# A change to a kernel

A Trainium2 kernel in Tile. Each change is traced through the code before it is run; then its result is given, and at the end why.

## The reference

~~~python
import math
import jax
import jax.numpy as jnp
from jax import lax
import numpy as np
D_MODEL = 1024
BATCH = 1
SEQ = 1024
DEPTH = 1
D_MIX = D_MODEL
D_CONV = D_MIX // 2
CONV_GROUPS = 8
D_GLA = D_MIX - D_CONV
GLA_HEADS = 4
HEAD_V = D_GLA // GLA_HEADS
HEAD_K = HEAD_V // 2
D_GLA_K = GLA_HEADS * HEAD_K
GATE_RANK = 16
GATE_NORMALIZER = 16.0
CHUNK = 64
D_FF = 2816
CONV_WIDTH = 3
EPS = 1e-6
SPLIT_SIZES = (D_CONV, D_CONV, D_CONV,
               D_GLA_K, D_GLA_K, D_GLA, D_GLA,
               GATE_RANK, GATE_RANK)
D_IN = sum(SPLIT_SIZES)
kernel_name = "hybrid_shortconv_gla_convffn_encoder"
def rmsnorm(x, g):
    xf = x.astype(jnp.float32)
    y = xf * lax.rsqrt(jnp.mean(xf * xf, axis=-1, keepdims=True) + EPS)
    return (y * g.astype(jnp.float32)).astype(x.dtype)
def dwconv3(x, w):
    xp = jnp.pad(x, ((0, 0), (1, 1), (0, 0)))
    return w[0] * xp[:, :-2] + w[1] * xp[:, 1:-1] + w[2] * xp[:, 2:]
def split_cols(p):
    idx, acc = [], 0
    for s in SPLIT_SIZES[:-1]:
        acc += s
        idx.append(acc)
    return jnp.split(p, idx, axis=-1)
def gla_chunked(q, k, v, log_a):
    b_, h_, L, dk = q.shape
    dv = v.shape[-1]
    n = L // CHUNK
    q = q.reshape(b_, h_, n, CHUNK, dk)
    k = k.reshape(b_, h_, n, CHUNK, dk)
    v = v.reshape(b_, h_, n, CHUNK, dv)
    cum = jnp.cumsum(log_a.reshape(b_, h_, n, CHUNK, dk), axis=3)
    cum_last = cum[:, :, :, -1:, :]
    q_in = q * jnp.exp(cum)
    k_in = k * jnp.exp(-cum)
    k_out = k * jnp.exp(cum_last - cum)
    mask = jnp.tril(jnp.ones((CHUNK, CHUNK), dtype=bool))
    scores = jnp.einsum('bhnid,bhnjd->bhnij', q_in, k_in)
    scores = jnp.where(mask, scores, 0.0)
    o_intra = jnp.einsum('bhnij,bhnje->bhnie', scores, v)
    kv = jnp.einsum('bhnjd,bhnje->bhnde', k_out, v)
    decay = jnp.exp(cum_last[:, :, :, 0, :])
    def step(state, inp):
        d_n, kv_n = inp
        return d_n[..., None] * state + kv_n, state
    _, s_prev = lax.scan(step, jnp.zeros((b_, h_, dk, dv), jnp.float32),
                         (jnp.moveaxis(decay, 2, 0), jnp.moveaxis(kv, 2, 0)))
    s_prev = jnp.moveaxis(s_prev, 0, 2)
    o_inter = jnp.einsum('bhnid,bhnde->bhnie', q_in, s_prev)
    return (o_intra + o_inter).reshape(b_, h_, L, dv)
def to_heads(t, d_head):
    b_, L, _ = t.shape
    return t.reshape(b_, L, -1, d_head).transpose(0, 2, 1, 3)
def gate_log_decay(lr, w_up, bias):
    pre = (lr @ w_up + bias).astype(jnp.float32)
    return jax.nn.log_sigmoid(pre) / GATE_NORMALIZER
def mixer(h, w_in, conv_a, gate_up_fwd, gate_bias_fwd, gate_up_bwd, gate_bias_bwd,
          gla_head_norm, w_out):
    p = h @ w_in
    gb, gc, gv, q, k, v, go, lr_f, lr_b = split_cols(p)
    y_a = gb * dwconv3(gc * gv, conv_a)
    la_f = gate_log_decay(lr_f, gate_up_fwd, gate_bias_fwd)
    la_b = gate_log_decay(lr_b, gate_up_bwd, gate_bias_bwd)
    qh = to_heads(q, HEAD_K).astype(jnp.float32) * (HEAD_K ** -0.5)
    kh = to_heads(k, HEAD_K).astype(jnp.float32)
    vh = to_heads(v, HEAD_V).astype(jnp.float32)
    af = to_heads(la_f, HEAD_K)
    ab = to_heads(la_b, HEAD_K)
    flip = lambda t: jnp.flip(t, axis=2)
    o_f = gla_chunked(qh, kh, vh, af)
    o_b = flip(gla_chunked(flip(qh), flip(kh), flip(vh), flip(ab)))
    o = o_f + o_b
    o = o * lax.rsqrt(jnp.mean(o * o, axis=-1, keepdims=True) + EPS) * gla_head_norm.astype(jnp.float32)
    b_, _, L, _ = o.shape
    o = o.transpose(0, 2, 1, 3).reshape(b_, L, D_GLA).astype(h.dtype)
    y_b = jax.nn.silu(go) * o
    y = jnp.concatenate([y_a, y_b], axis=-1)
    return y @ w_out
def conv_mlp(h, w_up, conv_w, w_down):
    u = dwconv3(h @ w_up, conv_w)
    gate, val = jnp.split(u, 2, axis=-1)
    return (jax.nn.silu(gate) * val) @ w_down
def setup_inputs(seed: int = 0) -> dict:
    key = jax.random.key(seed)
    ks = jax.random.split(key, 20)
    f32 = jnp.float32
    nrm = lambda k, shape, scale: jax.random.normal(k, shape, f32) * scale
    gain = lambda k, shape: 1.0 + 0.05 * jax.random.normal(k, shape, f32)
    return {
        "x": jax.random.normal(ks[0], (BATCH, SEQ, D_MODEL), f32),
        "norm_mix_pre": gain(ks[1], (DEPTH, D_MODEL)),
        "norm_mix_post": gain(ks[2], (DEPTH, D_MODEL)),
        "norm_ffn_pre": gain(ks[3], (DEPTH, D_MODEL)),
        "norm_ffn_post": gain(ks[4], (DEPTH, D_MODEL)),
        "w_in": nrm(ks[5], (DEPTH, D_MODEL, D_IN), D_MODEL ** -0.5),
        "conv_a": nrm(ks[6], (DEPTH, CONV_WIDTH, D_CONV), CONV_WIDTH ** -0.5),
        "gate_up_fwd": nrm(ks[7], (DEPTH, GATE_RANK, D_GLA_K), GATE_RANK ** -0.5),
        "gate_bias_fwd": nrm(ks[8], (DEPTH, D_GLA_K), 0.1),
        "gate_up_bwd": nrm(ks[9], (DEPTH, GATE_RANK, D_GLA_K), GATE_RANK ** -0.5),
        "gate_bias_bwd": nrm(ks[10], (DEPTH, D_GLA_K), 0.1),
        "gla_head_norm": gain(ks[11], (DEPTH, HEAD_V)),
        "w_out": nrm(ks[12], (DEPTH, D_MIX, D_MODEL), D_MIX ** -0.5),
        "w_up": nrm(ks[13], (DEPTH, D_MODEL, 2 * D_FF), D_MODEL ** -0.5),
        "conv_ffn": nrm(ks[14], (DEPTH, CONV_WIDTH, 2 * D_FF), CONV_WIDTH ** -0.5),
        "w_down": nrm(ks[15], (DEPTH, D_FF, D_MODEL), D_FF ** -0.5),
    }
def reference(x, norm_mix_pre, norm_mix_post, norm_ffn_pre, norm_ffn_post, w_in, conv_a,
              gate_up_fwd, gate_bias_fwd, gate_up_bwd, gate_bias_bwd, gla_head_norm,
              w_out, w_up, conv_ffn, w_down):
    for l in range(DEPTH):
        h = rmsnorm(x, norm_mix_pre[l])
        y = mixer(h, w_in[l], conv_a[l], gate_up_fwd[l], gate_bias_fwd[l], gate_up_bwd[l],
                  gate_bias_bwd[l], gla_head_norm[l], w_out[l])
        x = x + rmsnorm(y, norm_mix_post[l])
        h = rmsnorm(x, norm_ffn_pre[l])
        y = conv_mlp(h, w_up[l], conv_ffn[l], w_down[l])
        x = x + rmsnorm(y, norm_ffn_post[l])
    return x
_drawn_inputs = setup_inputs
def setup_inputs(seed=0):
    import zlib
    import numpy as np
    out = dict(_drawn_inputs(seed))
    spreads = {}
    factors = {'gate_bias_fwd': 4.621, 'gate_bias_bwd': 4.306}
    for name, (base, spread) in spreads.items():
        noise = np.random.default_rng([zlib.crc32(name.encode()), seed]).standard_normal(out[name].shape)
        drawn = base * np.exp(spread * noise) if base else spread * noise
        out[name] = jnp.asarray(drawn.astype(out[name].dtype))
    for name, factor in factors.items():
        out[name] = (out[name] * factor).astype(out[name].dtype)
    return out
~~~

## The kernel

This version passes the check below. Parts that the changes do not touch are left out, as marked.

~~~python
from contextlib import ExitStack
import concourse.bass as bass
import concourse.tile as tile
from concourse import mybir
from concourse.masks import make_identity
from concourse._compat import with_exitstack
F32 = mybir.dt.float32
F32R = mybir.dt.float32r
I32 = mybir.dt.int32
AF = mybir.ActivationFunctionType
ALU = mybir.AluOpType
PSUM = bass.MemoryType.PSUM
DRAM = bass.MemoryType.DRAM
P = 128
D = 1024
L = 1024
KT = D // P
NT = L // P
HALF = 512
HEADS = 4
DK = 64
DV = 128
CH = 64
NC = L // CH
RANK = 16
FF = 2816
NFC = FF // P
EPS = 1e-6
O_GB, O_GC, O_GV, O_Q, O_K, O_V, O_GO, O_LR = 0, 512, 1024, 1536, 1792, 2048, 2560, 3072
VR = 544
VH = VR // 2
NQ = NFC // 2
NG = -(-NFC // 4)
N_IDLE = 26
@with_exitstack
def kernel_body(
    ctx: ExitStack,
    tc: tile.TileContext,
    x: bass.AP,
    norm_mix_pre: bass.AP,
    norm_mix_post: bass.AP,
    norm_ffn_pre: bass.AP,
    norm_ffn_post: bass.AP,
    w_in: bass.AP,
    conv_a: bass.AP,
    gate_up_fwd: bass.AP,
    gate_bias_fwd: bass.AP,
    gate_up_bwd: bass.AP,
    gate_bias_bwd: bass.AP,
    gla_head_norm: bass.AP,
    w_out: bass.AP,
    w_up: bass.AP,
    conv_ffn: bass.AP,
    w_down: bass.AP,
    out: bass.AP,
):
    nc = tc.nc
    x = x[0]
    out = out[0]
    w_in = w_in[0].rearrange("(k p) n -> p k n", p=P)
    w_out = w_out[0]
    w_up = w_up[0].rearrange("(k p) n -> p k n", p=P)
    w_down = w_down[0]
    edge = ctx.enter_context(tc.tile_pool(name="edge", bufs=1, side="right"))
    edge.tile([P, 56], F32, tag="fill", name="fill_r")
    cpool = ctx.enter_context(tc.tile_pool(name="cpool", bufs=1))
    actp = ctx.enter_context(tc.tile_pool(name="actp", bufs=4))
    ypool = ctx.enter_context(tc.tile_pool(name="ypool", bufs=8))
    wpool = ctx.enter_context(tc.tile_pool(name="wpool", bufs=6))
    rawp = ctx.enter_context(tc.tile_pool(name="rawp", bufs=3))
    psp = ctx.enter_context(tc.tile_pool(name="psp", bufs=4, space=PSUM))
    dramp = ctx.enter_context(tc.tile_pool(name="dramp", bufs=8, space=DRAM))
    def ps_tile(name):
        return psp.tile([P, 1024], F32, tag="ps", name=name)
    def act_tile(name):
        return actp.tile([P, KT, HALF], F32R, tag="act", name=name)
    wu_d = dramp.tile([P, 4, 4, HALF], F32, tag="wud", name="wud", bufs=1)
    wu_p = {c: dramp.tile([P, 4, 4, P], F32, tag="wup", name=f"wup{c}", bufs=2) for c in (4, 5)}
    wd_d = [dramp.tile([P, 4, HALF], F32, tag="wdd", name=f"wdd{q}", bufs=NQ) for q in range(NQ)]
    def row_tile(name):
        return ypool.tile([P, D], F32, tag="y", name=name)
    def up_begin(k, tile, after):
        t = [tile(f"wu{k}{x}").rearrange("p (a n) -> p a n", a=2) for x in "gv"]
        for c, w in zip((0, FF), t):
            if after is not None:
                nc.gpsimd.tensor_copy(w[:, 0, 0:1], after)
            load = nc.gpsimd.dma_start(out=w, in_=w_up[:, k::4, c : c + HALF])
        loads.append(load)
        return t
    def block_sums(ag, av):
        nc.gpsimd.tensor_add(av[:, 1], av[:, 0], av[:, 1])
        nc.gpsimd.tensor_sub(av[:, 0], ag[:, 0], av[:, 0])
        nc.gpsimd.tensor_sub(ag[:, 0], av[:, 1], ag[:, 0])
        nc.gpsimd.tensor_sub(ag[:, 1], ag[:, 1], ag[:, 0])
    def up_end(k, ag, av):
        block_sums(ag, av)
        nc.gpsimd.dma_start(out=wu_d[:, 1:3, k, :], in_=av)
        nc.gpsimd.dma_start(out=wu_d[:, 0:4:3, k, :], in_=ag)
    def pair_begin(c, tile, after):
        t = [tile(f"wp{c}{x}") for x in "gv"]
        for o, w in zip((c, NFC + c), t):
            if after is not None:
                nc.gpsimd.tensor_copy(w[:, 0:1], after)
            v = w.rearrange("p (k n) -> p k n", n=P)
            for ks in (slice(0, 4), slice(4, KT)):
                load = nc.gpsimd.dma_start(out=v[:, ks], in_=w_up[:, ks, o * P : (o + 1) * P])
        loads.append(load)
        return [w.rearrange("p (a n) -> p a n", a=2) for w in t]
    def pair_end(c, ag, av):
        block_sums(ag, av)
        nc.gpsimd.dma_start(out=wu_p[c][:, 1:3].rearrange("p a k n -> p a (k n)"), in_=av)
        nc.gpsimd.dma_start(out=wu_p[c][:, 0:4:3].rearrange("p a k n -> p a (k n)"), in_=ag)
    def down_begin(q, tile, after):
        w1, w2 = (tile(f"wd{2 * q + i}r") for i in range(2))
        for i, w in enumerate((w1, w2)):
            if after is not None:
                nc.gpsimd.tensor_copy(w[:, 0:1], after)
            load = nc.gpsimd.dma_start(out=w, in_=w_down[(2 * q + i) * P : (2 * q + i + 1) * P, :])
        loads.append(load)
        return w1, w2
    def down_end(q, w1, w2):
        lo, hi = slice(0, HALF), slice(HALF, D)
        nc.gpsimd.tensor_sub(w1[:, lo], w1[:, hi], w1[:, lo])
        nc.gpsimd.tensor_sub(w1[:, hi], w2[:, hi], w1[:, hi])
        nc.gpsimd.tensor_sub(w2[:, hi], w2[:, hi], w1[:, lo])
        nc.gpsimd.tensor_sub(w2[:, lo], w2[:, lo], w2[:, hi])
        for i, w in enumerate((w1, w2)):
            nc.gpsimd.dma_start(out=wd_d[q][:, 2 * i : 2 * i + 2, :].rearrange("p a t -> p (a t)"), in_=w)
    def border_tile(name):
        return wpool.tile([P, D], F32R, tag="w", name=name).bitcast(F32)
    jobs = [(up_begin, up_end, i) for i in range(4)] + [(down_begin, down_end, q) for q in range(8)]
    jobs += [(pair_begin, pair_end, c) for c in (4, 5)] + [(down_begin, down_end, q) for q in range(8, NQ)]
    begun, loads = [], []
    def side(tile=row_tile, after=None, ahead=0):
        if jobs:
            begin, end, i = jobs.pop(0)
            begun.append((end, i, begin(i, tile, after)))
        while len(begun) > ahead:
            end, i, t = begun.pop(0)
            with tc.issue_after(loads[-1].ins) if ahead else ExitStack():
                end(i, *t)
    NPB = 21
    eps = cpool.tile([P, 1], F32, tag="eps", name="eps")
    prm = cpool.tile([P, P + NPB], F32, tag="prm", name="prm")
    ident = cpool.tile([P, P], F32, tag="ident", name="ident")
    make_identity(nc, ident)
    nc.vector.memset(eps, EPS)
    small = ctx.enter_context(tc.tile_pool(name="small", bufs=4))
    small.tile([P, 32], F32, tag="fill", name="fill_l", bufs=1)
    pinned = [False]
    def keep(ins):
        return tc.keep_in_program_order(ins) if pinned[0] else ins
    def rstd_of(ss, width, rest=None):
        n = ss.shape[1]
        v = small.tile([P, n], F32, tag=f"rv{n}", name="rv")
        a = small.tile([P, n], F32, tag=f"rs{n}", name="rs")
        t = small.tile([P, n], F32, tag=f"rt{n}", name="rt")
        bias = eps[:, 0:1] if rest is None else rest
        keep(nc.scalar.activation(a, ss, AF.Ln, bias=bias, scale=1.0 / width))
        keep(nc.vector.tensor_scalar(v, ss, 1.0 / width, bias, op0=ALU.mult, op1=ALU.add))
        keep(nc.scalar.activation(a, a, AF.Exp, scale=-0.5))
        if n == 1:
            keep(nc.vector.scalar_tensor_tensor(t, a, v[:, 0:1], a, op0=ALU.mult, op1=ALU.mult))
        else:
            nc.vector.tensor_mul(t, a, a)
            nc.vector.tensor_mul(t, t, v)
        keep(nc.vector.tensor_scalar(t, t, -0.5, 1.5, op0=ALU.mult, op1=ALU.add))
        keep(nc.vector.tensor_mul(a, a, t))
        return a
    def gain_tile(pool, g, name, bufs):
        t = pool.tile([P, D], F32, tag=name, name=name, bufs=bufs)
        nc.sync.dma_start(out=t, in_=g[0:1, :].broadcast_to([P, D]))
        return t
    def split_weight(raw, shape, name, pool=None, tag="w"):
        pool = pool or wpool
        hi = pool.tile(shape, F32R, tag=tag, name=name + "h")
        lo = pool.tile(shape, F32R, tag=tag, name=name + "l")
        nc.scalar.copy(hi, raw)
        nc.vector.tensor_sub(lo, raw, hi.bitcast(F32))
        return hi, lo
    def load_cols(pieces, name):
        n = sum(w for _, _, w in pieces)
        raw = rawp.tile([P, KT, n], F32, tag="raw", name=name + "r")
        o = 0
        for src, c0, w in pieces:
            nc.sync.dma_start(out=raw[:, :, o : o + w], in_=src[:, :, c0 : c0 + w])
            o += w
        return split_weight(raw, [P, KT, n], name)
    def act_table(name):
        tc.keep_in_program_order(nc.scalar.preload_act_table_set(name))
    def feature_chunk_halves(w, act, name, apart=False):
        wh, wl = w
        ps = ps_tile(name)
        for hf in range(2):
            if apart and hf:
                ps = ps_tile(name + "b")
            o = ps[:, hf * HALF : (hf + 1) * HALF]
            xh, xl = act[hf]
            for k in range(KT):
                keep(nc.tensor.matmul(o, wh[:, k, :], xh[:, k, :], start=(k == 0), stop=False))
                keep(nc.tensor.matmul(o, wh[:, k, :], xl[:, k, :], start=False, stop=False))
                keep(nc.tensor.matmul(o, wl[:, k, :], xh[:, k, :], start=False, stop=(k == KT - 1)))
                if k == KT // 2 - 1:
                    yield
            yield ps
    between = []
    def feature_chunk(w, act, name):
        wh, wl = w
        ps = ps_tile(name)
        o = [ps[:, hf * HALF : (hf + 1) * HALF] for hf in range(2)]
        for k in range(KT):
            for a, wt in ((0, wh), (1, wh), (0, wl)):
                for hf in range(2):
                    nc.tensor.matmul(o[hf], wt[:, k, :], act[hf][a][:, k, :], start=(k == 0 and wt is wh and a == 0),
                                     stop=(k == KT - 1 and wt is wl))
            if between:
                between.pop(0)()
        return ps
    def transpose_steps(h, act, t, name, parts=1):
        hi, lo = act[t // 4]
        sl = slice((t % 4) * P, (t % 4 + 1) * P)
        pieces = []
        for i in range(parts):
            ks = slice(i * KT // parts, (i + 1) * KT // parts)
            ps = ps_tile(f"{name}_{i}")[:, 0 : D // parts].rearrange("p (k t) -> p k t", t=P)
            for k in range(ks.start, ks.stop):
                keep(nc.tensor.transpose(ps[:, k - ks.start, :], h[:, k * P : (k + 1) * P], ident))
            pieces.append((ks, ps))
        yield
        for ks, ps in pieces:
            keep(nc.scalar.copy(hi[:, ks, sl], ps))
        yield
        for ks, ps in pieces:
            keep(nc.vector.tensor_sub(lo[:, ks, sl], ps, hi[:, ks, sl].bitcast(F32)))
    def transpose_split(h, act, t, name, parts=1):
        for _ in transpose_steps(h, act, t, name, parts):
            pass
    hT = [(act_tile(f"hTh{i}"), act_tile(f"hTl{i}")) for i in range(2)]
    mix = ExitStack()
    gp = mix.enter_context(tc.tile_pool(name="gp", bufs=1))
    V = [gp.tile([P, HEADS * DV], F32, tag=f"V{t}", name=f"V{t}") for t in range(NT)]
    lrT = gp.tile([96, L], F32R, tag="lrT", name="lrT")
    yT = [None] * KT
    def swish_gate(h):
        w = load_cols([(w_in, O_GO + h * P, P)], f"go{h}")
        ps = feature_chunk(w, hT, f"pgo{h}")
        yT[4 + h] = ypool.tile([P, L], F32, tag="y", name=f"yT{4 + h}")
        nc.scalar.activation(yT[4 + h], ps, AF.Silu)
    act_table("natural_log_exp_and_others")
    with ExitStack() as n1:
        np_ = n1.enter_context(tc.tile_pool(name="np", bufs=2))
        xts = [np_.tile([P, D], F32, tag="x", name=f"x{t}", bufs=4) for t in range(NT)]
        lr96 = np_.tile([P, NT, 96], F32R, tag="lr96", name="lr96", bufs=1)
        def load_x(t):
            nc.sync.dma_start(out=xts[t], in_=x[t * P : (t + 1) * P, :])
        def load_vr(i):
            pool = rawp if i < 3 else np_
            raw = pool.tile([P, 2, VR], F32, tag="raw", name=f"vr{i}r", bufs=3 if i < 3 else 1)
            nc.sync.dma_start(out=raw[:, :, 0:512], in_=w_in[:, 2 * i : 2 * i + 2, O_V : O_V + 512])
            nc.sync.dma_start(out=raw[:, :, 512:VR], in_=w_in[:, 2 * i : 2 * i + 2, O_LR : O_LR + 32])
            return raw
        load_x(0)
        g1 = gain_tile(np_, norm_mix_pre, "g1", 1)
        vraw = [load_vr(0), load_vr(1)]
        load_x(1)
        vraw += [load_vr(2), load_vr(3)]
        load_x(2)
        load_x(3)
        stk = np_.tile([P, 2, P], F32, tag="stk", name="stk", bufs=1)
        cf = conv_ffn[0].rearrange("t (r p) -> (t r) p", p=P)
        nc.sync.dma_start(out=stk[:, 0, :], in_=cf[0:P, :])
        nc.sync.dma_start(out=stk[0:4, 1, :], in_=cf[P : P + 4, :])
        nc.sync.dma_start(out=stk[4:16, 1, :], in_=conv_a[0].rearrange("t (r p) -> (t r) p", p=P))
        nc.sync.dma_start(out=stk[16:17, 1, :], in_=gla_head_norm[0:1, :])
        nc.sync.dma_start(out=stk[17:21, 1, 0:DK], in_=gate_bias_fwd[0].rearrange("(h p) -> h p", p=DK))
        nc.sync.dma_start(out=stk[17:21, 1, DK:P], in_=gate_bias_bwd[0].rearrange("(h p) -> h p", p=DK))
        hs = [None] * NT
        def vr_tiles(i):
            pool = wpool if i < 3 else np_
            return [pool.tile([P, 2, VR], F32R, tag="w", name=f"vr{i}{c}") for c in "hl"]
        vrw = [vr_tiles(i) for i in range(4)]
        def split_hi(i):
            keep(nc.scalar.copy(vrw[i][0], vraw[i]))
        def split_lo(i):
            keep(nc.vector.tensor_sub(vrw[i][1], vraw[i], vrw[i][0].bitcast(F32)))
        def norm_stats(t):
            hs[t] = h = np_.tile([P, D], F32, tag="h", name=f"h{t}")
            ss = small.tile([P, 1], F32, tag="ss", name=f"ss{t}")
            keep(nc.scalar.activation(h, xts[t], AF.Square, accum_out=ss))
            return rstd_of(ss, D)
        def norm_scale(t, rs, parts=1):
            for i in range(parts):
                r = slice(i * D // parts, (i + 1) * D // parts)
                keep(nc.vector.scalar_tensor_tensor(hs[t][:, r], xts[t][:, r], rs[:, 0:1], g1[:, r],
                                                    op0=ALU.mult, op1=ALU.mult))
        def proj_v(t, order):
            ps = ps_tile(f"pv{t}")
            th, tl = hT[t // 4]
            sl = slice((t % 4) * P, (t % 4 + 1) * P)
            for j, (k, i) in enumerate(order):
                wh, wl = vrw[k // 2]
                a, w = ((th, wh), (tl, wh), (th, wl))[i]
                for n in range(2):
                    keep(nc.tensor.matmul(ps[:, n * 512 : n * 512 + VH], a[:, k, sl],
                                          w[:, k % 2, n * VH : (n + 1) * VH],
                                          start=(j == 0), stop=(j == 3 * KT - 1)))
                yield
            nc.scalar.copy(V[t][:, 0:VH], ps[:, 0:VH])
            nc.scalar.copy(V[t][:, VH:512], ps[:, 512 : 512 + 512 - VH])
            lr = ps[:, 512 + 512 - VH : 512 + VH]
            z = lr96[:, t, :]
            nc.vector.tensor_copy(z[:, 0:32], lr)
            nc.vector.tensor_sub(z[:, 32:64], lr, z[:, 0:32].bitcast(F32))
            nc.vector.tensor_copy(z[:, 64:96], z[:, 0:32].bitcast(F32))
        def take(it, n):
            for _ in range(n):
                next(it, None)
        pinned[0] = True
        idle = ps_tile("idle")[:, 0:P]
        for _ in range(N_IDLE):
            keep(nc.tensor.transpose(idle, ident, ident))
        rs = norm_stats(0)
        norm_scale(0, rs, 2)
        split_hi(0)
        split_lo(0)
        transpose_split(hs[0], hT, 0, "tx0", 2)
        split_hi(1)
        split_lo(1)
        norm_scale(1, norm_stats(1))
        split_hi(2)
        order = [(0, 0), (1, 0), (0, 2), (1, 2), (2, 0), (3, 0), (0, 1), (1, 1), (2, 1), (3, 1), (2, 2), (3, 2)]
        order += [(k, i) for ks in ((4, 5), (6, 7)) for i in (0, 1) for k in ks] + [(k, 2) for k in range(4, KT)]
        pv = proj_v(0, order)
        take(pv, 16)
        ht = transpose_steps(hs[1], hT, 1, "tx1")
        take(ht, 1)
        split_hi(3)
        split_lo(2)
        take(ht, 1)
        split_lo(3)
        take(ht, 1)
        norm_scale(2, norm_stats(2))
        take(pv, 9)
        order = [(k, i) for i in (0, 2, 1) for k in range(KT)]
        for t in range(1, NT):
            pv = proj_v(t, order)
            if t == 1:
                take(pv, 12)
            if t + 2 < NT:
                norm_scale(t + 2, norm_stats(t + 2))
            if t + 1 < NT:
                transpose_split(hs[t + 1], hT, t + 1, f"tx{t + 1}")
            if t + 3 < NT:
                load_x(t + 3)
            take(pv, 25)
            if t == 2:
                pinned[0] = False
            if t >= 2:
                side(after=hs[t][:, 0:1], ahead=1)
        swish_gate(0)
        side(ahead=1)
# ... lines 362 to 369 left out
    def ffn_tap(t, r):
        return prm[:, t * 44 + r : t * 44 + r + 1]
    def conv_tap(t, r):
        return prm[:, 132 + t * 4 + r : 132 + t * 4 + r + 1]
    g_head = prm[:, 144:145]
    def gate_bias(h):
        return prm[:, 145 + h : 146 + h]
    up_raw = gp.tile([32, HEADS, P], F32, tag="upraw", name="upraw")
    up96 = gp.tile([96, HEADS, P], F32R, tag="up96", name="up96")
# ... lines 379 to 385 left out
    mask = gp.tile([P, 2, CH], I32, tag="mask", name="mask")
    rst = gp.tile([P, NC, CH], F32, tag="rst", name="rst")
    rstv = rst.rearrange("p c i -> p (c i)")
    Am = gp.tile([P, 2, HALF], F32, tag="Am", name="Am")
# ... lines 390 to 403 left out
    mp = units.enter_context(tc.tile_pool(name="mp", bufs=1, side="right"))
    def unit(tag, name, dt=F32, bufs=1):
        return mp.tile([P, L], dt, tag=tag, name=name, bufs=bufs)
    S = mp.tile([P, NC, DV], F32, tag="S", name="S")
# ... lines 408 to 410 left out
    def gla_head(h):
# ... lines 412 to 414 left out
        kd = unit("kd", f"kd{h}")
        nc.scalar.activation(qd[0:DK], ps[0:DK], AF.Copy, scale=DK ** -0.5)
        nc.scalar.activation(qd[DK:P], ps[0:DK], AF.Copy, scale=DK ** -0.5)
        nc.vector.tensor_copy(kd[0:DK], ps[DK:P])
        nc.scalar.copy(kd[DK:P], ps[DK:P])
# ... lines 420 to 425 left out
        cum = unit("cum", f"cum{h}")
        nc.scalar.activation(cum, pg, AF.Abs, bias=gate_bias(h))
        nc.vector.tensor_scalar(m, pg, gate_bias(h), 0.0, op0=ALU.add, op1=ALU.min)
        nc.scalar.activation(cum, cum, AF.Exp, scale=-1.0)
        nc.scalar.activation(cum, cum, AF.Ln, bias=1.0)
        nc.vector.tensor_sub(m, m, cum)
        nc.vector.tensor_tensor_scan(cum[0:DK], rstv[0:DK], m[0:DK], 0.0, op0=ALU.mult, op1=ALU.add)
        nc.vector.tensor_tensor_scan(cum[DK:P, ::-1], rstv[DK:P, ::-1], m[DK:P, ::-1], 0.0, op0=ALU.mult, op1=ALU.add)
        cl = small.tile([P, NC], F32, tag="cl", name=f"cl{h}")
        dec = small.tile([P, NC], F32, tag="dec", name=f"dec{h}")
# ... lines 436 to 438 left out
        s = 1.0 / 16.0
        nc.scalar.activation(dec, cl, AF.Exp, scale=s)
        kin = unit("kin", f"kin{h}")
        nc.scalar.activation(m, cum, AF.Exp, scale=s)
        nc.scalar.activation(kin, cum, AF.Exp, scale=-s)
        nc.vector.tensor_sub(cumv, cl.unsqueeze(2).to_broadcast([P, NC, CH]), cumv)
        nc.scalar.activation(cum, cum, AF.Exp, scale=s)
        nc.vector.tensor_mul(qd, qd, m)
        nc.vector.tensor_mul(kin, kin, kd)
        nc.vector.tensor_mul(cum, cum, kd)
        yield
        A = gp.tile([P, HALF], F32, tag="A", name=f"A{h}")
        tiles = {}
        def decayed():
            pk = ps_tile(f"pko{h}")
            for t in range(NT):
                nc.tensor.transpose(pk[:, t * P : (t + 1) * P], cum[:, t * P : (t + 1) * P], ident)
            tiles["koT"] = unit("koT", f"koT{h}")
            nc.scalar.copy(tiles["koT"], pk)
# ... lines 458 to 500 left out
        def step_f(c):
            nc.vector.scalar_tensor_tensor(S[0:DK, c + 1, :], S[0:DK, c, :], dec[0:DK, c : c + 1], S[0:DK, c + 1, :],
                                           op0=ALU.mult, op1=ALU.add)
        def step_b(c):
            nc.vector.scalar_tensor_tensor(S[DK:P, c - 1, :], S[DK:P, c, :], dec[DK:P, c : c + 1], S[DK:P, c - 1, :],
                                           op0=ALU.mult, op1=ALU.add)
        def scan():
            for c in range(1, 8):
                step_f(c)
            for i in range(8, 15):
                step_b(NC + 6 - i)
                step_f(i)
            for c in range(7, 0, -1):
                step_b(c)
# ... lines 515 to 535 left out
        ss = small.tile([P, NT], F32, tag="ssh", name=f"ssh{h}")
        with tc.high_priority() if h == 0 else ExitStack():
            nc.scalar.activation(on, po, AF.Square)
            nc.vector.reduce_sum(out=ss, in_=ov, axis=mybir.AxisListType.X)
            rs = rstd_of(ss, DV)
            nc.vector.tensor_mul(ov, po.rearrange("p (t d) -> p t d", d=DV), rs.unsqueeze(2).to_broadcast([P, NT, DV]))
        yield
        def outputs():
            pt = ps_tile(f"pot{h}")
            ptv = pt.rearrange("p (a b c i) -> p a b c i", b=2, c=2, i=CH)
            for s in range(NT):
                nc.tensor.transpose(ptv[:, s % 4, :, s // 4, :], on[:, s * P : (s + 1) * P], ident)
            nc.vector.scalar_tensor_tensor(yT[4 + h], pt, g_head, yT[4 + h], op0=ALU.mult, op1=ALU.mult)
        if h + 1 < HEADS:
            between.append(outputs)
        else:
            outputs()
    def conv_tile(j, last):
# ... lines 554 to 561 left out
        u = unit("cu", f"u{j}")
        nc.scalar.activation(u, c, AF.Copy, scale=conv_tap(1, j))
        nc.vector.scalar_tensor_tensor(u[:, 1:L], c[:, 0 : L - 1], conv_tap(0, j), u[:, 1:L], op0=ALU.mult, op1=ALU.add)
        nc.vector.scalar_tensor_tensor(u[:, 0 : L - 1], c[:, 1:L], conv_tap(2, j), u[:, 0 : L - 1],
                                       op0=ALU.mult, op1=ALU.add)
        yield
        w = load_cols([(w_in, O_GB + j * P, P)], f"gb{j}")
        yT[j] = ypool.tile([P, L], F32, tag="y", name=f"yT{j}")
# ... lines 570 to 578 left out
    def conv_steps():
        for j in range(4):
            yield from conv_tile(j, j == 3)
            yield
# ... lines 583 to 610 left out
    w2p = ffn.enter_context(tc.tile_pool(name="w2p", bufs=4))
    def act2_tile(name, shape=(P, KT, HALF)):
        return act2.tile(list(shape), F32R, tag="act2", name=name)
    def split(hi, lo, src):
        nc.scalar.copy(hi, src)
        nc.vector.tensor_sub(lo, src, hi.bitcast(F32))
    cvp = ffn.enter_context(tc.tile_pool(name="cvp", bufs=3))
    korder = [4, 5, 6, 7, 0, 1, 2, 3]
    def piece(tag, name):
        if tag in ("w", "r"):
            return (w2p if tag == "w" else cvp).tile([P, D], F32R, tag=tag, name=name)
        return unit(tag, name, F32R, 2 if tag == "qd" else 1)
    homes = [("qd", "kd"), ("m", "cum"), ("kin", "koT"), ("qd", "r"), ("r", "r"), ("S",), ("w", "sq"), ("cc", "cu")]
    wo = {}
    for k, home in zip(korder, homes):
        raw = rawp.tile([P, D], F32, tag="raw", name=f"wo{k}r")
        nc.sync.dma_start(out=raw, in_=w_out[k * P : (k + 1) * P, :])
        if len(home) == 1:
            both = mp.tile([P, 2, D], F32R, tag=home[0], name=f"wo{k}")
# ... lines 630 to 635 left out
    def split_y(hf):
        for k in korder:
            split(yS[hf][0][:, k, :], yS[hf][1][:, k, :], yT[k][:, hf * HALF : (hf + 1) * HALF])
    x2d = [dramp.tile([P, D], F32, tag="x2d", name=f"x2d{t}") for t in range(NT)]
    ep = ExitStack()
    op = ep.enter_context(tc.tile_pool(name="op", bufs=1))
# ... lines 642 to 645 left out
    def behind(t):
        stack = ExitStack()
        for ins in normed[t]:
            stack.enter_context(tc.issue_after(ins.ins))
        return stack
    def w_out_tile(t):
# ... lines 652 to 656 left out
        for i, k in enumerate(korder):
            wh, wl = wo[k]
            for q, (a, w) in enumerate(((yh, wh), (yh, wl), (yl, wh))):
                for n in range(2):
                    ins = nc.tensor.matmul(ps[:, n * HALF : (n + 1) * HALF], a[:, k, sl], w[:, n * HALF : (n + 1) * HALF],
                                           start=(i == 0 and q == 0), stop=(i == KT - 1 and q == 2))
                    if t == 0:
                        tc.keep_in_program_order(ins)
        tmp = row_tile(f"tmp{t}")
        hn[t] = tmp
        ss = small.tile([P, 1], F32, tag="ss", name=f"ssy{t}")
        nc.scalar.activation(tmp, ps, AF.Square, accum_out=ss)
        rs = rstd_of(ss, D)
        nc.vector.scalar_tensor_tensor(tmp, ps, rs[:, 0:1], gpost, op0=ALU.mult, op1=ALU.mult)
        nc.vector.tensor_add(x2, tmp, x2)
        nc.sync.dma_start(out=x2d[t], in_=x2)
        ss = small.tile([P, 1], F32, tag="ss", name=f"ssx{t}")
        normed_a = nc.scalar.activation(tmp, x2, AF.Square, accum_out=ss)
        rs = rstd_of(ss, D)
        normed[t] = normed_a, nc.vector.scalar_tensor_tensor(tmp, x2, rs[:, 0:1], g2, op0=ALU.mult, op1=ALU.mult)
    b1 = []
    sums = [None] * 4
# ... lines 679 to 706 left out
    side()
    assert not jobs and not begun
    h2_transpose(0)
    h2_transpose(1)
# ... lines 711 to 714 left out
    def w_tile(name, shape):
        n_w[0] += 1
        pool = wpool if n_w[0] % 10 < 6 else w2p
        return pool.tile(shape, F32R, tag="w", name=name)
    def product(o, a, b, start):
        (ah, al), (bh, bl) = a, b
        for k in range(4):
            for q, (w, m) in enumerate(((ah, bh), (ah, bl), (al, bh))):
                nc.tensor.matmul(o, w[:, k, :], m[:, k, :], start=start and k == 0 and q == 0, stop=k == 3 and q == 2,
                                 skip_group_check=True)
    def spare_tile(name):
        return w_tile(name, [P, D]).bitcast(F32)
    n_raw = [0]
    N_R = 2
    def raw_tile(shape, name, ring=2):
        n_raw[0] += 1
        if ring == 2 and n_raw[0] % 6 >= 3:
            return cvp.tile(shape, F32, tag="r", name=name)
        return rawp.tile(shape, F32, tag="raw", name=name)
    def load(shape, src, name, ring=2):
        raw = raw_tile(shape, name, ring)
        nc.sync.dma_start(out=raw, in_=src)
        return raw
    def load_gate(c, ring=2):
        return load([P, KT, P], w_up[:, :, c * P : (c + 1) * P], f"ug{c}r", ring)
    def split_gate(c, rg):
        h, l = (w_tile(f"ug{c}{x}", [P, KT, P]) for x in "hl")
        split(h, l, rg)
        return (h[:, 0:4], l[:, 0:4]), (h[:, 4:8], l[:, 4:8])
    def split_sums(c, z, name):
        h, l = (w_tile(f"us{c}{name}{x}", [P, 2, 4, P]) for x in "hl")
        split(h, l, z)
        return (h[:, 0], l[:, 0]), (h[:, 1], l[:, 1])
    def split_last(c, rv):
        w = w_tile(f"uv{c}", [P, 2, 4, P])
        split(w[:, 0], w[:, 1], rv)
        return w[:, 0], w[:, 1]
    pair = {}
    N_EARLY, N_DRAM = 4, 6
    def begin_sums(c, ring=2):
        t = pair.setdefault(c, {})
        g = wu_d[:, :, :, c * P : (c + 1) * P] if c < N_EARLY else wu_p[c]
        t["r23"], t["r14"] = (raw_tile([P, 2, 4, P], f"us{c}{i}r", ring) for i in range(2))
        for i, z in enumerate((t["r23"], t["r14"])):
            for a in range(2):
                nc.sync.dma_start(out=z[:, a], in_=g[:, 2 * i + a])
        r = (NFC + c) * P
        t["rv"] = load([P, 4, P], w_up[:, 4:8, r : r + P], f"uv{c}r", ring)
    def sum_tile(c, i, shape, name):
        if c % 2 == 0:
            pool, tag = ((sp, "r"), (sp, "r"), (cvp, "r"), (cvp, "r"))[i]
        else:
            pool, tag = ((rawp, "raw"), (rawp, "raw"), (rawp, "raw"), (cvp, "r"))[i]
        return pool.tile(shape, F32, tag=tag, name=name)
    def make_sums(c):
        t = pair.setdefault(c, {})
        t["rg"], rv = (sum_tile(c, i, [P, KT, P], f"u{x}{c}r") for i, x in enumerate("gv"))
        for w, o in ((t["rg"], c), (rv, NFC + c)):
            nc.sync.dma_start(out=w, in_=w_up[:, :, o * P : (o + 1) * P])
        t["r23"], t["r14"] = (sum_tile(c, 2 + i, [P, 2, 4, P], f"us{c}{i}r") for i in range(2))
        t["rv"] = rv[:, 4:8]
        s2, s3, s1, s4 = t["r23"][:, 0], t["r23"][:, 1], t["r14"][:, 0], t["r14"][:, 1]
        nc.gpsimd.tensor_add(s1, rv[:, 0:4], rv[:, 4:8])
        nc.gpsimd.tensor_sub(s2, s1, t["rg"][:, 0:4])
        nc.gpsimd.tensor_sub(s3, t["rg"][:, 0:4], rv[:, 0:4])
        nc.gpsimd.tensor_sub(s4, t["rg"][:, 4:8], s2)
    def begin(c, t=None):
        pair[c] = {}
        raw = load_gate(c, 0)
        with ExitStack() if t is None else behind(t):
            pair[c]["a11"], pair[c]["a12"] = split_gate(c, raw)
    def bank(name):
        return ps_tile(name)[:, 0:HALF]
    def first(c, pa=None, cv=None):
        s = pair[c]
        s["pa"] = bank(f"pa{c}") if pa is None else pa
        s["cv"] = row_tile(f"cv{c}") if cv is None else cv
        product(s["pa"], s["a11"], (b1[0][:, 0:4], b1[1][:, 0:4]), True)
    def first_out(c):
        nc.scalar.copy(pair[c]["cv"][:, 0:HALF], pair[c]["pa"])
    def second(c):
        s = pair[c]
        product(s["pa"], s["a12"], (b1[0][:, 4:8], b1[1][:, 4:8]), False)
    def early_cv(c):
        return cvp.tile([P, D], F32, tag="r", name=f"cv{c}")
# ... lines 800 to 811 left out
    act2 = ffn.enter_context(tc.tile_pool(name="act2", bufs=3, side="right"))
    sp = ffn.enter_context(tc.tile_pool(name="sp", bufs=N_R))
    h2_transpose(5)
    early = [ps_tile(f"pa{i}") for i in range(2)]
    def early_bank(c):
        return early[c // 2][:, c % 2 * HALF : (c % 2 + 1) * HALF]
# ... lines 818 to 832 left out
    T = {}
    def block_tile(n, name):
        T[n] = act_tile(name) if n in (1, 2) else act2_tile(name)
        v = T[n].rearrange("p (a k) t -> p a k t", a=2)
        T[n] = (v[:, 0], v[:, 1])
        return T[n]
    def split_block(n, src):
        h, l = block_tile(n, f"t{n}")
        for i in range(4):
            sl = slice(i * P, (i + 1) * P)
            split(h[:, :, sl], l[:, :, sl], src(i))
    def last_block(i):
        return b22[i // 2][:, i % 2]
    def sum_1(i):
        t1, t2 = sums[i][:, 0:4], sums[i][:, 4:8]
        nc.vector.tensor_sub(t1, last_block(i), t2)
        return t1
    def sum_4(i):
        sl = slice(i * P, (i + 1) * P)
        t4 = sums[i][:, 4:8]
        nc.vector.tensor_sub(t4, b1[0][:, 4:8, sl].bitcast(F32), t4)
        nc.vector.tensor_add(t4, t4, b1[1][:, 4:8, sl].bitcast(F32))
        return t4
# ... lines 856 to 858 left out
    split_block(4, sum_4)
    pair[0]["a22"] = split_last(0, pair[0]["rv"])
    split_block(5, last_block)
    act_d = [dramp.tile([P, 7, HALF], F32, tag="actd", name=f"actd{q}", bufs=NQ) for q in range(NQ)]
    odd = {}
    def dwconv(r, src, name):
        u = row_tile(name)
        nc.scalar.activation(u, src, AF.Copy, scale=ffn_tap(1, r))
        nc.vector.scalar_tensor_tensor(u[:, 1:L], src[:, 0 : L - 1], ffn_tap(0, r), u[:, 1:L], op0=ALU.mult, op1=ALU.add)
        nc.vector.scalar_tensor_tensor(u[:, 0 : L - 1], src[:, 1:L], ffn_tap(2, r), u[:, 0 : L - 1],
                                       op0=ALU.mult, op1=ALU.add)
        return u
    def up(c, before=iter(())):
# ... lines 872 to 876 left out
        if N_EARLY <= c + 2 < N_DRAM:
            g = (sp, cvp)[c % 2].tile([P, KT, P], F32, tag="r", name=f"ug{c + 2}r")
# ... lines 879 to 892 left out
        with tc.high_priority() if c == 0 else ExitStack():
            nc.vector.tensor_add(cg[:, hi], cv[:, lo], pb)
        if t is not None and n >= N_EARLY:
            t["a11"], t["a12"] = split_gate(n, t["rg"])
        next(before, None)
        if not early:
            second(c)
        nc.scalar.copy(cg[:, lo], pa)
        apart = early and c > 0
        src = cv[:, lo]
        for m in (5, 7) if apart else (7, 5):
# ... lines 904 to 907 left out
            else:
                product(pb, s["s3"], T[3], False)
                nc.vector.tensor_add(cv[:, hi], src, pb)
                if t is not None:
                    t["s2"], t["s3"] = split_sums(n, t["r23"], "a")
                next(before, None)
            src = cv[:, hi]
        for m in (3, 4) if apart else (4, 3):
# ... lines 916 to 918 left out
            else:
                product(pb, s["a22"], T[4], False)
                nc.vector.tensor_add(cv[:, lo], cv[:, lo], pb)
                if t is not None:
                    t["s1"], t["s4"] = split_sums(n, t["r14"], "b")
                next(before, None)
        if t is not None:
            t["a22"] = split_last(n, t["rv"])
        for _ in before:
            pass
# ... lines 929 to 932 left out
    def gate_and_store(c, cg, cv):
# ... lines 934 to 957 left out
        store(out=act_d[q][:, 5:7, :], in_=z34)
    rest = iter(())
    for c in range(NFC):
        rest = up(c, rest)
    for _ in rest:
        pass
    act_table("natural_log_exp_and_others")
    gpost2 = rawp.tile([P, D], F32, tag="raw", name="gpost2")
# ... lines 966 to 968 left out
    def operands(m, q):
        raw = raw_tile([P, 2, HALF], f"d{m}_{q}r")
        w = which[m]
        here = m < 3 and q == NQ - 1
        if not here:
            nc.sync.dma_start(out=raw[:, 0, :], in_=act_d[q][:, w[0], :])
        if w[1] is None:
            r = (2 * q + w[2]) * P
            nc.sync.dma_start(out=raw[:, 1, :], in_=w_down[r : r + P, w[3] : w[3] + HALF])
        else:
            nc.sync.dma_start(out=raw[:, 1, :], in_=wd_d[q][:, w[1], :])
        if m == 2 and q < 4:
            h, l = (w_tile(f"d{m}_{q}{x}", [P, 2, HALF]) for x in "hl")
        else:
# ... lines 983 to 986 left out
            h, l = b[:, 0:2], b[:, 2:4]
        with tc.issue_after(act_after[NFC - 2].ins) if m == 2 and q >= 4 else ExitStack():
            if here:
                split(h[:, 1], l[:, 1], raw[:, 1])
# ... lines 991 to 995 left out
    def passes(o, h, l, t, start, stop, r=slice(0, HALF)):
        sl = slice(t * P, (t + 1) * P)
        for i, (a, b) in enumerate(((h, h), (h, l), (l, h))):
            nc.tensor.matmul(o, a[:, 0, sl], b[:, 1, r], start=start and i == 0, stop=stop and i == 2,
                             skip_group_check=True)
    def big_product(m, banks, start):
        for q in range(NQ):
            h, l = operands(m, q)
            for t in range(4):
                passes(banks[t], h, l, t, start and q == 0, q == NQ - 1)
    def four_banks(name):
        tiles = [ps_tile(f"{name}{i}") for i in range(2)]
        return [tiles[t % 2][:, t // 2 * HALF : (t // 2 + 1) * HALF] for t in range(4)]
    lo, hi = slice(0, HALF), slice(HALF, D)
    y = [row_tile(f"y{t}") for t in range(NT)]
    def evict(rows, half, bank, add=None):
        for t in range(4):
            o = y[rows + t][:, half]
            if add is None:
                nc.scalar.copy(o, bank[t])
            else:
                done = nc.vector.tensor_add(o, y[add[0] + t][:, add[1]], bank[t])
        return done if add else None
    pa = four_banks("pda")
    big_product(2, pa, True)
# ... lines 1021 to 1038 left out
    def out_tile(t):
        x2 = raw_tile([P, D], f"x2r{t}")
        (nc.gpsimd if t < 4 else nc.sync).dma_start(out=x2, in_=x2d[t])
        o = w_tile(f"o{t}", [P, D]).bitcast(F32)
        yg = w_tile(f"yg{t}", [P, D]).bitcast(F32)
        ss = small.tile([P, 3], F32, tag="ssf", name=f"ssf{t}")
        return x2, o, yg, ss
    def finish(t, x2, yg, o, rs):
        if t == NT - 2:
            nc.scalar.activation(o, yg, AF.Copy, scale=rs[:, 0:1])
            nc.gpsimd.tensor_add(o, o, x2)
            nc.gpsimd.dma_start(out=out[t * P : (t + 1) * P, :], in_=o)
            return
        for r in (lo, hi) if t == NT - 1 else (slice(0, D),):
            nc.vector.scalar_tensor_tensor(o[:, r], yg[:, r], rs[:, 0:1], x2[:, r], op0=ALU.mult, op1=ALU.add)
            (nc.gpsimd if t < 4 else nc.sync).dma_start(out=out[t * P : (t + 1) * P, r], in_=o[:, r])
    for t in range(4):
        x2, o, yg, ss = out_tile(t)
        with tc.issue_after(done_a.ins), tc.issue_after(done_v.ins):
            nc.scalar.activation(o, y[t], AF.Square, accum_out=ss[:, 0:1])
            nc.vector.tensor_mul(yg, y[t], gpost2)
            finish(t, x2, yg, o, rstd_of(ss[:, 0:1], D))
    for t in range(4):
        r4 = 4 + t
        x2, o, yg, ss = out_tile(r4)
        with tc.issue_after(done_a.ins):
            nc.scalar.activation(o[:, hi], y[r4][:, hi], AF.Square, accum_out=ss[:, 0:1])
        nc.vector.tensor_mul(yg[:, hi], y[r4][:, hi], gpost2[:, hi])
        rest = eps[:, 0:1]
        edges = (0, 256, HALF) if t == 3 else (0, HALF)
        n_p = len(edges) - 1
        for i, (e0, e1) in enumerate(zip(edges, edges[1:])):
# ... lines 1071 to 1074 left out
            for q in range(NQ):
                passes(bank[:, r], *ops4[q], t, fresh and q == 0, q == NQ - 1, r)
            src = bank[:, r]
            if fresh:
                src = y[r4][:, r]
                nc.vector.tensor_add(src, src, bank[:, r])
            nc.scalar.activation(o[:, r], src, AF.Square, accum_out=ss[:, i + 1 : i + 2])
            s1 = ss[:, i : i + 1]
            nc.vector.tensor_scalar(s1, s1, 1.0 / D, rest, op0=ALU.mult, op1=ALU.add)
            rest = s1
            nc.vector.tensor_mul(yg[:, r], src, gpost2[:, r])
        finish(r4, x2, yg, o, rstd_of(ss[:, n_p : n_p + 1], D, rest))
    ffn.close()
_INS = ['x', 'norm_mix_pre', 'norm_mix_post', 'norm_ffn_pre', 'norm_ffn_post', 'w_in', 'conv_a',
        'gate_up_fwd', 'gate_bias_fwd', 'gate_up_bwd', 'gate_bias_bwd', 'gla_head_norm',
        'w_out', 'w_up', 'conv_ffn', 'w_down']
_OUTS = [((1, 1024, 1024), 'float32')]
def kernel(**inputs):
# ... lines 1093 to 1099 left out
    for name in _INS:
        a = _np.ascontiguousarray(inputs[name])
        arrays[f"in_{name}_dram"] = a
        args.append(nc.dram_tensor(f"in_{name}_dram", a.shape, _mybir.dt.from_np(a.dtype), kind="ExternalInput").ap())
    for i, (shape, dtype) in enumerate(_OUTS):
        dt = _mybir.dt.from_np(_np.dtype(dtype))
        args.append(nc.dram_tensor(f"out_{i}_dram", shape, dt, kind="ExternalOutput").ap())
# ... lines 1107 to 1112 left out
~~~

## The check

Each version is built for the chip and then run in the instruction-level simulator with its race detector on. The run must end, and the outputs must be finite and agree with the reference within bounds. A version can fail by a data race, a semaphore race, a deadlock, NaN or inf, wrong values, a read of memory that it has not written, or a refusal by the build. The simulator fills memory that was never written with NaN and refuses most reads of bytes that still belong to an earlier tile. Tile gives a tile its slot at its first write; tiles of one tag take their slots in the order in which the code first writes them, while other ready work may be reordered; a deadlock over slots is found when the kernel is built.

## Change 1, to the kernel above

~~~diff
--- before.py
+++ after.py
@@ -152,9 +152,18 @@
         return tc.keep_in_program_order(ins) if pinned[0] else ins
     def rstd_of(ss, width, rest=None):
         n = ss.shape[1]
-        v = small.tile([P, n], F32, tag=f"rv{n}", name="rv")
         a = small.tile([P, n], F32, tag=f"rs{n}", name="rs")
         t = small.tile([P, n], F32, tag=f"rt{n}", name="rt")
+        if n == 1 and rest is None:
+            c = width * EPS
+            keep(nc.vector.tensor_scalar(a, ss, c, -0.5, op0=ALU.add, op1=ALU.mult))
+            keep(nc.vector.scalar_tensor_tensor(t, ss, c, a, op0=ALU.add, op1=ALU.mult))
+            r = width ** 0.5
+            keep(nc.vector.tensor_scalar(t, t, a[:, 0:1], -0.5, op0=ALU.mult, op1=ALU.mult))
+            keep(nc.vector.scalar_tensor_tensor(a, t, 1.5, a, op0=ALU.add, op1=ALU.mult))
+            keep(nc.vector.tensor_scalar(a, a, r, None, op0=ALU.mult))
+            return a
+        v = small.tile([P, n], F32, tag=f"rv{n}", name="rv")
         bias = eps[:, 0:1] if rest is None else rest
         keep(nc.scalar.activation(a, ss, AF.Ln, bias=bias, scale=1.0 / width))
         keep(nc.vector.tensor_scalar(v, ss, 1.0 / width, bias, op0=ALU.mult, op1=ALU.add))
~~~

### Trace

1. The diff has one hunk, in `rstd_of`.
   - The `v` allocation (tag `rv{n}`) moves below a new branch.
   - For `n == 1 and rest is None`, five VectorE instructions on `[P, 1]` tiles `a` (tag rs1) and `t` (tag rt1) replace the Ln/Exp activations and the refinement.
   - The path for n = 8 or a given `rest` keeps its instructions.

2. Callers that take the branch: `norm_stats` for the eight first-norm tiles, both calls in `w_out_tile`, and the first of the two closing loops over `t in range(4)`. The head call passes `[P, NT]`, so n = 8. The last loop passes `rest` and stays on the old path, where `v` is still allocated before `tensor_scalar(v, ...)` writes it.

3. Is any byte read before it is written? `a` is first written by `tensor_scalar(a, ss, c, -0.5, ...)`, which reads only `ss`, filled by `accum_out=ss`. `t` is first written by the next line from `ss` and `a`. Later lines read only `a` and `t`. That question is settled by the first two added lines.

4. Are the operands legal and ordered? All are fp32 SBUF tiles on 128 partitions, starting at partition 0, so the two-input instructions stay in one quadrant. Pointer plus immediate, as in `tensor_scalar(t, t, a[:, 0:1], -0.5, ...)`, already appears in `tensor_scalar(m, pg, gate_bias(h), 0.0, ...)`. The Trainium skill's VectorE page warns that the pipeline drain does not make a same-engine read-after-write safe. The five instructions form such a chain, but Tile tracks these tile accesses and emits the needed semaphores. `keep` pins them in the order written, which is the dependency order, so no cycle arises.

5. Slots: tags rs1 and rt1 keep `bufs=4` and one allocation per call, while rv1 is used less often. The removed `eps` read and ScalarE work leave no dangling consumer; `eps` is still used as `rest = eps[:, 0:1]`. No slot wait is added.

6. Arithmetic. Let z = ss + width·EPS. For D = 1024, c = 0.001024 and the drawn x gives ss near 1024, so z ≈ 1024.
   - Line 1, ops add then mult: a = −0.5·z ≈ −512.
   - Line 2: t = (ss + c)·a = −0.5·z² ≈ −524288.
   - Line 3: t = t·a·(−0.5) = −0.125·z³ ≈ −1.34e8.
   - Line 4: a = (t + 1.5)·a ≈ 6.87e10.
   - Line 5: a = 32·a ≈ 2.2e12.

   The old code returned 1/sqrt(ss/1024 + EPS), about 1.

7. Could the five lines still be a reciprocal square root in disguise? The refinement assumes line 1 leaves z^(−0.5): then t = z^0.5, next −0.5, then a·1.0, then scaling by sqrt(width). But line 1's `op1=ALU.mult` multiplies by −0.5; nothing raises to a power. The result is a polynomial in z, about 0.0625·z⁴·32, wrong on every row.

8. First trip: tile 0, `norm_scale(0, rs, 2)` writes h of order 2e12. Tiles 1 through 7 behave alike, since every row's ss is near 1024. That is finite in fp32, and the projections into `V`, the gate ranks and the heads are also around 1e12.

9. Does it remain finite? In `gla_head`, line `tensor_scalar(m, pg, gate_bias(h), 0.0, op0=ALU.add, op1=ALU.min)` gives about −1e12 for roughly half the entries, assuming the omitted gate matmul follows the reference. `Exp(-|pg|)` becomes 0 and `Ln(0 + 1)` gives 0, so m keeps its huge negative value. The scan accumulates it to −1e12 and below. Then `activation(kin, cum, AF.Exp, scale=-s)` evaluates exp of about +1e11, which overflows to inf, while `activation(m, cum, AF.Exp, scale=s)` gives 0. `tensor_mul(qd, qd, m)` yields 0 and `tensor_mul(kin, kin, kd)` yields ±inf.

10. The score lines are left out, but the reference contracts q_in with k_in, so 0·inf terms make NaN on kept entries. Independently, the conv branch multiplies three projections of order 1e12, about 1e37, and `activation(tmp, ps, AF.Square, accum_out=ss)` overflows on values that size. Two routes therefore leave finite range.

11. Forecast: storage, ordering and operand forms close. The certain fault is the missing power in the first added line. It scales the normalised rows by about 2e12, and the gate exponential turns this into inf and then NaN before any finite output can be compared. Non-finite values rank ahead of merely wrong ones.

Verdict before the run: it produces NaN or inf (chance of passing: 2 in 100).

### Result

The version produced NaN or inf.

~~~text
NonfiniteError: dt.float32@cum0_1271_set:[[1024, 128], [1, 1024]]_acted has 129016 nonfinite elements, 98.431396484375%
~~~

## Why change 1 failed

Another version passed the same check. Against the failing version:

~~~diff
--- before.py
+++ after.py
@@ -152,22 +152,12 @@
         return tc.keep_in_program_order(ins) if pinned[0] else ins
     def rstd_of(ss, width, rest=None):
         n = ss.shape[1]
+        v = small.tile([P, n], F32, tag=f"rv{n}", name="rv")
         a = small.tile([P, n], F32, tag=f"rs{n}", name="rs")
         t = small.tile([P, n], F32, tag=f"rt{n}", name="rt")
-        if n == 1 and rest is None:
-            c = width * EPS
-            keep(nc.vector.tensor_scalar(a, ss, c, -0.5, op0=ALU.add, op1=ALU.mult))
-            keep(nc.vector.scalar_tensor_tensor(t, ss, c, a, op0=ALU.add, op1=ALU.mult))
-            r = width ** 0.5
-            keep(nc.vector.tensor_scalar(t, t, a[:, 0:1], -0.5, op0=ALU.mult, op1=ALU.mult))
-            keep(nc.vector.scalar_tensor_tensor(a, t, 1.5, a, op0=ALU.add, op1=ALU.mult))
-            keep(nc.vector.tensor_scalar(a, a, r, None, op0=ALU.mult))
-            return a
-        v = small.tile([P, n], F32, tag=f"rv{n}", name="rv")
         bias = eps[:, 0:1] if rest is None else rest
-        keep(nc.scalar.activation(a, ss, AF.Ln, bias=bias, scale=1.0 / width))
+        keep(nc.scalar.activation(a, ss, AF.Abs_reciprocal_sqrt, bias=bias, scale=1.0 / width))
         keep(nc.vector.tensor_scalar(v, ss, 1.0 / width, bias, op0=ALU.mult, op1=ALU.add))
-        keep(nc.scalar.activation(a, a, AF.Exp, scale=-0.5))
         if n == 1:
             keep(nc.vector.scalar_tensor_tensor(t, a, v[:, 0:1], a, op0=ALU.mult, op1=ALU.mult))
         else:
~~~

The first added line, `tensor_scalar(a, ss, c, -0.5, op0=ALU.add, op1=ALU.mult)`, multiplies z = ss + c by −0.5 where the refinement needs z to the power −0.5. With z about 1024 the chain gives a = −512, t = −524288, t = −1.34e8, a = 6.87e10, and 2.2e12 after `r`, where about 1 is right. Gate inputs therefore reach about 1e12. Where the input is negative, `m` stays near −1e12 and the scan sums it. `activation(kin, cum, AF.Exp, scale=-s)` then overflows.

The message names cum0 "acted", likely this activation of `cum`. A scan entry stays finite only until the chunk's first negative input: 1/2 + 1/4 + ... is about 1 per 64-entry chunk, so 2048 finite entries are expected; 131072 − 129016 = 2056.

The repair deletes the five lines and takes `AF.Abs_reciprocal_sqrt` of ss/width plus bias, followed by the retained `v` refinement. That cures the arithmetic. The deciding rule comes from the code: `op1` is a multiply. A chip would compute the same wrong scale, so it is harmed.

The trace in hindsight. Steps 6 and 7 decided it: the missing power and the factor 2.2e12, both of which recount correctly; step 9 named the overflowing `kin` exponential.

Step 4 is false in "`keep` pins them in the order written": `keep` pins only while `pinned[0]` is true, and it is set false at t == 2, so the norms of tiles 5 to 7, `w_out_tile` and the final loop are unpinned. Tile's dependency tracking still orders them.

The finite count of 2056 supports step 9's assumption about the left-out gate matmul. Step 10's NaN in the left-out scores and its convolution route are not run; the stop came earlier. The passing version lacks that huge scale.

To carry over. When a rewritten reciprocal square root ends in Newton refinement, put one typical number through the seed line and check that what comes out is really z to the power −0.5, since a multiply by −0.5 looks much like an exponent.
